# A change to a kernel

A Trainium2 kernel in Tile. Each change is traced through the code before it is run; then its result is given, and at the end why.

## The inputs

From the reference program:

~~~python
D_MODEL = 1024
BATCH = 1
SEQ = 512
DEPTH = 2
D_FF = 2816
PLE_DIM = 256
CONV_WIDTH = 3
CONV_CH = 512
S5_CH = 512
S5_GROUP = 16
S5_GROUPS = S5_CH // S5_GROUP
S5_STATE = 64
AB_IN = 3 * CONV_CH + S5_CH
N_HEADS = 8
HEAD_DIM = 128
N_KV_HEADS = 2
IDX_HEADS = 8
IDX_DIM = 64
TOPK_MAX = 256
Q_BLOCK = 128
C_SIZES = (N_HEADS * HEAD_DIM, N_KV_HEADS * HEAD_DIM, N_KV_HEADS * HEAD_DIM,
           IDX_HEADS * IDX_DIM, IDX_DIM, IDX_HEADS)
C_SPLITS = tuple(int(v) for v in np.cumsum(C_SIZES)[:-1])
C_IN = int(sum(C_SIZES))
ROPE_THETA = 500000.0
ROT_FRAC = 4
LN_EPS = 1e-5
DN_ALPHA = (2 * DEPTH) ** 0.25
DN_BETA = (8 * DEPTH) ** -0.25
N_EVEN = (DEPTH + 1) // 2
N_ODD = DEPTH // 2
kernel_name = 'hybrid_conv_s5_dsa_macaron_deepnorm'
~~~

The reference program's inputs, by name, type and shape:

~~~text
x: float32 [1, 512, 1024]
p: float32 [2, 1, 512, 256]
positions: int32 [1, 512]
ln_g: float32 [2, 3, 1024]
ln_b: float32 [2, 3, 1024]
ffn_w1: float32 [2, 2, 1024, 2816]
ffn_w3: float32 [2, 2, 1024, 2816]
ffn_w2: float32 [2, 2, 2816, 1024]
ple_w_proj: float32 [2, 256, 1024]
ple_w_gate: float32 [2, 1024, 1024]
ab_w_in: float32 [1, 1024, 2048]
ab_w_out: float32 [1, 1024, 1024]
conv_w: float32 [1, 3, 512]
s5_lam_re: float32 [1, 32, 64]
s5_lam_im: float32 [1, 32, 64]
s5_log_dt: float32 [1, 32]
s5_b_re: float32 [1, 32, 64, 16]
s5_b_im: float32 [1, 32, 64, 16]
s5_c_re: float32 [1, 32, 16, 64]
s5_c_im: float32 [1, 32, 16, 64]
s5_d: float32 [1, 512]
s5_w_glu: float32 [1, 512, 512]
s5_b_glu: float32 [1, 512]
c_w_in: float32 [1, 1024, 2120]
c_w_out: float32 [1, 1024, 1024]
~~~

## The kernel

This version passes the check below. Parts that the changes do not touch are left out, as marked.

~~~python
import math
from contextlib import ExitStack
import numpy as np
import concourse.bass as bass
import concourse.tile as tile
from concourse import mybir
from concourse._compat import with_exitstack
F = mybir.dt.float32
R = mybir.dt.float32r
I32 = mybir.dt.int32
AF = mybir.ActivationFunctionType
OP = mybir.AluOpType
P = 128
T = 512
HALF = T // 2
D = 1024
KD = D // P
FF = 2816
NF = FF // P
ALPHA = math.sqrt(2.0)
EPS = 1e-5
CHUNKS = ((0, 8), (8, 16), (16, 22))
TAIL = 4
WIDE = 1024
ROUND = 12582912.0
NEG = -3.0e38
TAKEN = -3.39e38
FAR = -1.0e30
TOPK = 128
WI_SCALE = 8 ** -0.5 * 64 ** -0.5
QK_SCALE = P ** -0.5
def short_parts(x, n):
    out = []
    for _ in range(n):
        m, e = math.frexp(x)
        part = math.ldexp(math.floor(m * 256), e - 8)
        out.append(part)
        x -= part
    return out + [float(np.float32(x))]
PI_PARTS = short_parts(math.pi, 4)
class Stream:
    LOAD, SPLIT = 6, 4
    def __init__(self, nc, ctx, tc, pieces):
        self.nc, self.pieces, self.n = nc, pieces, len(pieces)
        self.raw_pool = ctx.enter_context(tc.tile_pool(name="wraw", bufs=3))
        self.pool = ctx.enter_context(tc.tile_pool(name="wsplit", bufs=5))
        self.raw, self.got = {}, {}
        self.loaded = self.split = self.used = self.freed = 0
        self.lo_engine = nc.vector
    def _load(self):
        i = self.loaded
        t = self.raw[i] = self.raw_pool.tile([P, WIDE], F, name="wraw", tag="wraw")
        self.nc.sync.dma_start(t, self.pieces[i])
        self.loaded += 1
    def parts(self):
        return [self.pool.tile([P, WIDE], R, name=f"w{s}", tag=f"w{s}") for s in ("hi", "lo")]
    def cut(self, t, hi, lo):
        self.nc.scalar.copy(hi, t)
        self.lo_engine.tensor_sub(lo, t, hi.bitcast(F))
    def _split(self):
        i = self.split
        while self.loaded <= i:
            self._load()
        self.got[i] = self.parts()
        self.cut(self.raw.pop(i), *self.got[i])
        self.split += 1
    def half(self, i, h, split):
        c = slice(h * WIDE // 2, (h + 1) * WIDE // 2)
        if not split:
            if h == 0:
                self.raw[i] = self.raw_pool.tile([P, WIDE], F, name="wraw", tag="wraw")
                self.loaded += 1
            self.nc.sync.dma_start(self.raw[i][:, c], self.pieces[i][:, c])
            return
        if h == 0:
            self.got[i] = self.parts()
            self.split += 1
        self.cut(self.raw[i][:, c], *(x[:, c] for x in self.got[i]))
    def ahead(self):
        while self.loaded < min(self.n, self.freed + self.LOAD):
            self._load()
        while self.split < min(self.n, self.freed + self.SPLIT):
            self._split()
    def take(self):
        i = self.used
        while self.split <= i:
            self._split()
        self.used += 1
        return self.got.pop(i)
    def free(self, n=1):
        for _ in range(n):
            self.freed += 1
            self.ahead()
class Norm:
    def __init__(self, p, ln, h):
        self.p, self.ln, self.h = p, ln, h
        self.fwd, self.off = {}, {}
        self.st = p.work.tile([P, 2, 2, 6], F, name="lnst")
    def fwd_bank(self, q, c):
        if (q, c) not in self.fwd:
            self.fwd[q, c] = self.p.bank("L" if q == 0 else "D" if self.h and c else "U")
        return self.fwd[q, c]
    def transposes(self, js, qs=(0, 1)):
        p = self.p
        for q in qs:
            for j in js:
                t0 = self.h * HALF + q * P
                b = self.fwd_bank(q, j // 4)
                p.nc.tensor.transpose(b[:, (j % 4) * P:(j % 4 + 1) * P], p.u[:, j, t0:t0 + P], p.ident)
    def stats(self, c, qs=(0, 1)):
        for q in qs:
            self.p.nc.vector.bn_stats(self.st[:, q, c, :], self.fwd_bank(q, c))
    def variance(self):
        p, v = self.p, self.p.nc.vector
        self.mv = p.work.tile([P, 2, 2], F, name="lnmv")
        for q in range(2):
            v.bn_aggr(self.mv[:, q, :], self.st[:, q])
    def rstd(self):
        p, v, mv = self.p, self.p.nc.vector, self.mv
        n, y, z, m = (p.work.tile([P, 2], F, name=f"ln{s}") for s in "nyzm")
        v.tensor_scalar(n, mv[:, :, 1], EPS, None, op0=OP.add)
        v.tensor_scalar(y.bitcast(I32), n.bitcast(I32), 1, None, op0=OP.logical_shift_right)
        v.tensor_scalar(y.bitcast(I32), y.bitcast(I32), -1.0, float(0x5F3759DF), op0=OP.mult, op1=OP.add)
        v.tensor_scalar(n, n, -0.5, None, op0=OP.mult)
        for _ in range(3):
            for q in range(2):
                v.scalar_tensor_tensor(z[:, q:q + 1], y[:, q:q + 1], n[:, q:q + 1], y[:, q:q + 1],
                                       op0=OP.mult, op1=OP.mult)
            for q in range(2):
                v.scalar_tensor_tensor(y[:, q:q + 1], z[:, q:q + 1], 1.5, y[:, q:q + 1],
                                       op0=OP.add, op1=OP.mult)
        v.scalar_tensor_tensor(m, mv[:, :, 0], -1.0, y, op0=OP.mult, op1=OP.mult)
        self.ym = y, m
    def rows(self):
        p = self.p
        self.sc = [p.bank("U" if self.h == 0 else "L")[:, :HALF] for _ in range(2)]
        for i in (1, 0):
            for q in range(2):
                p.nc.tensor.transpose(self.sc[i][:, q * P:(q + 1) * P],
                                      self.ym[i][:, q:q + 1].to_broadcast([P, P]), p.ident)
    def part(self, jp):
        p = self.p
        js = slice(2 * jp, 2 * jp + 2)
        cols = slice(self.h * HALF, (self.h + 1) * HALF)
        return [x[:, js, cols] for x in (p.u, *p.x)]
    def offset(self, jp):
        p = self.p
        if jp % 2 == 0:
            t = p.work.tile([P, 2, T], F, name="lnt", tag="t4").rearrange("p s (q t) -> p s q t", q=2)
            self.off[jp], self.off[jp + 1] = t[:, 0], t[:, 1]
        for s in range(2):
            gam, bet = (p.lnw[:, self.ln, i, 2 * jp + s:2 * jp + s + 1] for i in range(2))
            p.nc.scalar.activation(self.off[jp][:, s], self.sc[1], AF.Identity, bias=bet, scale=gam)
    def scale(self, jp):
        p, v = self.p, self.p.nc.vector
        u = self.part(jp)[0]
        for s in range(2):
            gam = p.lnw[:, self.ln, 0, 2 * jp + s:2 * jp + s + 1]
            v.scalar_tensor_tensor(u[:, s], u[:, s], gam, self.sc[0], op0=OP.mult, op1=OP.mult)
    def out(self, jp):
        p = self.p
        u, hi, _ = self.part(jp)
        p.nc.vector.tensor_add(u, u, self.off.pop(jp))
        p.nc.scalar.copy(hi, u)
    def low(self, jp, engine=None):
        u, hi, lo = self.part(jp)
        (engine or self.p.nc.vector).tensor_sub(lo, u, hi.bitcast(F))
    def step(self, i):
        if i == 0:
            if self.h == 0:
                self.transposes((6, 7))
                self.stats(1)
            else:
                self.transposes((6, 7), (0,))
                self.transposes((4, 5, 6, 7), (1,))
                self.stats(1)
            self.variance()
        elif i == 3 + self.h:
            self.rows()
    def after(self, i):
        p, pool = self.p, self.p.nc.gpsimd
        if i == 0:
            if self.h:
                self.first.low(2)
            self.rstd()
            if self.h:
                self.first.low(3)
        i -= self.h
        if i == 3:
            self.offset(0)
            self.offset(1)
            self.scale(0)
            self.scale(1)
            self.out(0)
            if self.h:
                self.out(1)
            self.offset(2)
            self.low(0, None if self.h else pool)
        elif i == 4:
            self.offset(3)
            self.scale(2)
            if self.h == 0:
                self.out(1)
            else:
                self.low(1, pool)
        elif i == 5:
            if self.h == 0:
                self.low(1)
            self.scale(3)
            self.out(2)
            self.out(3)
        elif i == 6 and self.h:
            self.low(2)
            self.low(3)
class Program:
    def __init__(self, ctx, tc, a):
# ... lines 217 to 219 left out
        self.keep = ctx.enter_context(tc.tile_pool(name="keep", bufs=1))
        self.work = ctx.enter_context(tc.tile_pool(name="work", bufs=2))
        self.psum = ctx.enter_context(tc.tile_pool(name="psum", bufs=1, space=bass.MemoryType.PSUM))
        self.dram = ctx.enter_context(tc.tile_pool(name="dram", bufs=1, space=bass.MemoryType.DRAM))
        self.pairs = ctx.enter_context(tc.tile_pool(name="pairs", bufs=2))
        wts = a["wts"]
        pieces = [wts[i] for i in range(wts.shape[0])]
        self.ws = Stream(nc, ctx, tc, pieces)
        self.u = self.keep.tile([P, KD, T], F, name="u")
        self.ident = self.keep.tile([P, P], F, name="ident")
        self.lnw = self.keep.tile([P, 6, 2, KD], F, name="lnw")
        self.bgs = None
        self.pending = None
    def bank(self, tag):
        return self.psum.tile([P, T], F, name=tag, tag=tag, bufs={"U": 4, "D": 2, "L": 2}[tag])
    def pair(self):
        return tuple(self.pairs.tile([P, KD, T], R, name=f"x{s}", tag=f"x{s}") for s in "hl")
    def bg(self, n=1):
        for _ in range(n):
            if self.bgs is not None and next(self.bgs, self) is self:
                self.bgs = None
    def bg_all(self):
        while self.bgs is not None:
            self.bg()
    def mm(self, out, w, x, ks, xs, cols, first=True, last=True):
        (wh, wl), (xh, xl) = w, x
        n = len(ks)
        for i, (k, xk) in enumerate(zip(ks, xs)):
            s = slice(k * P, (k + 1) * P)
            for j, (p, q) in enumerate(((wh, xh), (wh, xl), (wl, xh))):
                self.nc.tensor.matmul(out, lhsT=p[:, s], rhs=q[:, xk, cols],
                                      start=first and i == 0 and j == 0,
                                      stop=last and i == n - 1 and j == 2)
    def token_major(self, out, w, n, t):
        per = KD // len(w)
        for k in range(KD):
            c = slice((k % per) * n, (k % per + 1) * n)
            xh, xl = (x[:, k, t * P:(t + 1) * P] for x in self.x)
            wh, wl = (x[:, c] for x in w[k // per])
            for j, (x, y) in enumerate(((xh, wh), (xh, wl), (xl, wh))):
                self.nc.tensor.matmul(out, lhsT=x, rhs=y, start=k == 0 and j == 0, stop=k == KD - 1 and j == 2)
    def whole(self):
        w = self.ws.take()
        b = self.bank("U")
        self.mm(b, w, self.x, range(KD), range(KD), slice(0, T))
        self.ws.free()
        return b
    def group(self, done):
        ws = self.ws
        w = [ws.take() for _ in range(4)]
        p = [self.bank("U") for _ in range(4)]
        for h in range(2):
            cols = slice(h * HALF, (h + 1) * HALF)
            step = 0
            for k0 in range(0, KD, 4):
                for m in range(0, 4, 2):
                    for k in range(k0, k0 + 4):
                        for q in (m, m + 1):
                            self.mm(p[q][:, cols], w[q], self.x, [k], [k], cols, k == 0, k == KD - 1)
                        if h == 0 and k % 2:
                            self.pending.step(step)
                            self.pending.after(step)
                            step += 1
                    if h and k0:
                        done(m, p[m:m + 2])
                        ws.free(2)
            ws.lo_engine = self.nc.vector
            ws.SPLIT = 4
    def group_whole(self, done):
        ws = self.ws
        w = [ws.take() for _ in range(4)]
        p = [self.bank("U") for _ in range(4)]
        for k in range(KD):
            for q in range(4):
                self.mm(p[q], w[q], self.x, [k], [k], slice(0, T), k == 0, k == KD - 1)
        ws.SPLIT = 4
        for m in range(0, 4, 2):
            done(m, p[m:m + 2])
            ws.free(2)
    def split_pair(self, pair, j, src, lo=None):
        nc = self.nc
        hi, low = pair
        nc.scalar.copy(hi[:, j, :], src)
        (lo or nc.gpsimd).tensor_sub(low[:, j, :], src, hi[:, j, :].bitcast(F))
    def begin(self):
        nc, ws = self.nc, self.ws
        self.x = self.pair()
        io = self.work.tile([P, P], I32, name="io", tag="t4")
        nc.gpsimd.iota(io, pattern=[[1, P]], base=0, channel_multiplier=-1)
        nc.vector.tensor_scalar(self.ident, io, 0.0, None, op0=OP.is_equal)
        b = self.bank("D")
        for _ in range(9):
            nc.tensor.matmul(b[:, :P], lhsT=self.ident, rhs=self.ident, start=True, stop=True)
        order = [(0, 0), 0, 1, 2, (0, 1), 3, 4, 5, (1, 0), (1, 1), 6, 7]
        for i in order:
            if isinstance(i, tuple):
                ws.half(*i, False)
            else:
                nc.sync.dma_start(self.u[:, i, :], self.a["x"][:, i, :])
        nc.scalar.dma_start(self.lnw, self.a["lnw"])
        for i in order:
            if isinstance(i, tuple):
                ws.half(*i, True)
            else:
                self.split_pair(self.x, i, self.u[:, i, :], nc.vector)
        ws.raw.clear()
        ws.ahead()
    def first_two(self, cut):
        ws = self.ws
        w = [ws.take() for _ in range(2)]
        b = [self.bank("U") for _ in range(2)]
        for k0, k1 in ((0, cut), (cut, KD)):
            for i in range(2):
                self.mm(b[i], w[i], self.x, range(k0, k1), range(k0, k1), slice(0, T), k0 == 0, k1 == KD)
        ws.free(2)
        return b
    def gate(self, pa, pb, g, i):
        nc = self.nc
        t = self.work.tile([P, 2, T], F, name="gt", tag="t4")
        nc.scalar.activation(t[:, 0], pa, AF.Silu)
        nc.vector.scalar_tensor_tensor(t[:, 1], t[:, 0], 0.5, pb, op0=OP.mult, op1=OP.mult)
        self.split_pair(g, i, t[:, 1])
    def ffn(self, ln, bg=0):
        ws = self.ws
        for c, (f0, f1) in enumerate(CHUNKS):
            g = self.pair()
            f = f0
            if c == 0 and ln:
                run = self.group if self.pending else self.group_whole
                run(lambda m, b: self.gate(b[0], b[1], g, m // 2))
                self.pending = None
                f += 2
            while f < f1:
                if f == 0 and ln == 0:
                    pa, pb = self.first_two(6)
                else:
                    pa = self.whole()
                    self.bg(bg)
                    pb = self.whole()
                self.bg(bg)
                self.gate(pa, pb, g, f - f0)
                f += 1
            n = f1 - f0
            if c < len(CHUNKS) - 1:
                for j in range(KD):
                    self.down(ws.take(), 0, g, range(n), j, c == 0)
                    ws.free()
                    self.bg(bg)
            else:
                self.bg_all()
                n -= TAIL
                per = KD // n
                for j in range(KD):
                    if j % per == 0:
                        w = ws.take()
                    self.down(w, (j % per) * n, g, range(n), j, False)
                    if j % per == per - 1:
                        ws.free()
                self.tail(g, n, ln)
    def down(self, w, k0, g, fs, j, first):
        d = self.bank("D")
        self.mm(d, w, g, range(k0, k0 + len(fs)), fs, slice(0, T))
        self.add_u(self.u[:, j, :], d, first)
    def add_u(self, u, d, first):
        if first:
            self.nc.vector.scalar_tensor_tensor(u, u, ALPHA, d, op0=OP.mult, op1=OP.add)
        else:
            self.nc.vector.tensor_add(u, u, d)
    def tail(self, g, g0, ln):
        ws, u = self.ws, self.u
        w = [ws.take() for _ in range(4)]
        ws.lo_engine = self.nc.gpsimd
        ws.SPLIT = 5
        ws.ahead()
        lns = [Norm(self, ln, h) for h in range(2)]
        lns[1].first = lns[0]
        for h in range(2):
            cols = slice(h * HALF, (h + 1) * HALF)
            if h == 1:
                self.x = self.pair()
            for jp in range(4):
                d = self.bank("D")
                for s in range(2):
                    o = d[:, s * HALF:(s + 1) * HALF]
                    self.mm(o, w[jp], g, range(s * TAIL, (s + 1) * TAIL), range(g0, g0 + TAIL), cols)
                    if h == 1:
                        lns[0].step(2 * jp + s)
                        if jp + s == 0:
                            lns[0].after(0)
                uu = u[:, 2 * jp:2 * jp + 2, cols]
                self.add_u(uu, d.rearrange("p (s t) -> p s t", s=2), False)
                if h == 0 and jp:
                    lns[0].transposes((2 * jp - 2, 2 * jp - 1))
                    if jp == 2:
                        lns[0].stats(0)
                elif jp >= 2:
                    if jp == 2:
                        lns[1].transposes(range(4))
                        lns[1].stats(0)
                    else:
                        lns[1].transposes((4, 5), (0,))
                if h == 1:
                    if jp:
                        lns[0].after(jp + 2)
                    ws.free()
        self.pending = lns[1]
    def exp_of(self, pool, out, x, shape):
        v = self.nc.vector
        n, r, e = (pool.tile(shape, F, name=f"ex{s}", tag=f"e{s}") for s in "nre")
        c = pool.tile(shape, F, name="exc", tag="ec")
# ... lines 430 to 446 left out
    def sin_cos(self, pool, sin, cos, x, shape):
        v = self.nc.vector
        n, r, q, s = (pool.tile(shape, F, name=f"sc{s}", tag=f"e{s}") for s in "nrec")
        src = x
# ... lines 451 to 482 left out
    def cmul(self, pool, out, a, b, shape, tag):
        v = self.nc.vector
        t = pool.tile(shape, F, name="cm", tag=tag)
# ... lines 486 to 490 left out
        t = pool.tile(shape, F, name="cm", tag=tag)
# ... lines 492 to 496 left out
    def s5_setup(self, es):
        nc, a = self.nc, self.a
        v = nc.vector
        pool = es.enter_context(self.tc.tile_pool(name="s5set", bufs=1))
        S = [P, 16]
        big = [pool.tile([P, 4096], F, name=f"big{i}", tag=f"big{i}") for i in range(2)]
        prm = pool.tile([P, 3, 16], F, name="prm")
        bc = pool.tile([P, 4, 16, 16], F, name="bc")
# ... lines 505 to 507 left out
        t = {k: pool.tile(S, F, name=f"s5{k}") for k in
# ... lines 509 to 535 left out
        self.s5r = self.keep.tile(S, F, name="s5r")
# ... lines 537 to 541 left out
        e = [[pool.tile(S, F, name=f"e{i}{s}") for s in "ri"] for i in range(2)]
        def square(out, x):
            v.tensor_mul(out[0], x[0], x[0])
            v.tensor_mul(t["x"], x[1], x[1])
            v.tensor_sub(out[0], out[0], t["x"])
            v.scalar_tensor_tensor(out[1], x[0], 2.0, x[1], op0=OP.mult, op1=OP.mult)
# ... lines 548 to 576 left out
        packs = self.s5d = [self.dram.tile([P, 3584], F, name=f"s5d{i}") for i in range(4)]
# ... lines 578 to 582 left out
        C = [P, 16, 16]
        ca = [x[:, :, None].to_broadcast(C) for x in (t["ar"], t["ai"])]
        cf = [x[:, :, None].to_broadcast(C) for x in (t["fr"], t["fi"])]
        bb = [[pool.tile(C, F, name=f"bb{i}{s}") for s in "ri"] for i in range(2)]
        b0 = [pool.tile([P, 16, 32], F, name=f"b0{s}") for s in "ri"]
# ... lines 588 to 591 left out
        yield
        def diagonal(dst, src, sign=None):
            for half in range(2):
                rows = slice(64 * half, 64 * half + 64)
                o = dst[rows, :, 16 * half:16 * half + 16]
                if sign is None:
                    v.tensor_copy(o, src[rows])
                else:
                    v.tensor_scalar(o, src[rows], sign, None, op0=OP.mult)
# ... lines 601 to 611 left out
        SB = big[0].rearrange("p (f r q s) -> p f r q s", f=4, r=2, q=4)
# ... lines 613 to 622 left out
        CB = big[1].rearrange("p (r i t c) -> p r i t c", r=2, i=16, t=4)
        nc.gpsimd.memset(big[1], 0.0)
        cc = [[pool.tile(C, F, name=f"bb{i}{s}") for s in "ri"] for i in range(2)]
        c0 = [pool.tile([P, 16, 32], F, name=f"c0{s}") for s in "ri"]
# ... lines 627 to 645 left out
        KB = big[0][:, :2048].rearrange("p (f q s) -> p f q s", f=4, q=4)
        nc.gpsimd.memset(KB, 0.0)
        skip = pool.tile([P, 16], F, name="skip")
# ... lines 649 to 675 left out
    def mixer_ab(self, ln):
        nc, ws, a = self.nc, self.ws, self.a
        v = nc.vector
        es = ExitStack()
        pool = es.enter_context(self.tc.tile_pool(name="ab", bufs=1))
        small = pool.tile([P, 16], F, name="small")
        nc.gpsimd.dma_start(small, a["abs"])
        bglu, cw = small[:, 0:4], small[:, 4:16].rearrange("p (c j) -> p c j", j=3)
        ut = [pool.tile([P, 4, P], F, name=f"ut{f}") for f in range(4)]
        us, z = {}, {}
        Y = self.pair()
        packs = {}
        def load(f):
            packs[f] = pool.tile([P, 3584], F, name="pack", tag="pack", bufs=2)
            nc.sync.dma_start(packs[f], self.s5d[f])
        load(0)
        load(1)
        def have_u(m, b):
            for i in range(2):
                us[m + i] = pool.tile([P, 4, P], F, name="us", tag="uz", bufs=4)
                nc.scalar.copy(us[m + i], b[i].rearrange("p (k t) -> p t k", t=4))
            if m == 0:
                along(0)
        def along(f):
            x = us.pop(f)
            turn_steps(lambda q, t: (ut[f][32 * t:32 * t + 32, q, :], x[32 * q:32 * q + 32, t, :]))
        def turn_steps(pair):
            for q in range(4):
                for t in range(4):
                    (nc.scalar.copy if t % 2 else nc.vector.tensor_copy)(*pair(q, t))
        self.group(have_u)
        self.pending = None
        hz = {}
        def states(f):
            pk = packs[f]
            SB = pk[:, 1024:2048].rearrange("p (r q s) -> p r q s", r=2, q=4)
            b = [self.bank("D") for _ in range(2)]
            uu = ut[f]
            for r in range(2):
                for q in range(4):
                    nc.tensor.matmul(b[r][:, q * P:(q + 1) * P], lhsT=SB[:, r, q, :], rhs=uu[:, q, :],
                                     start=True, stop=True)
            c, s = pk[:, 0:512], pk[:, 512:1024]
            t1 = self.work.tile([P, 2, T], F, name="m1", tag="t4")
            t2 = self.work.tile([P, 2, T], F, name="m2", tag="t4")
            zz = pool.tile([P, 2, T], F, name="zz")
            v.tensor_mul(t1[:, 0], b[0], c)
            v.tensor_mul(t1[:, 1], b[1], s)
            nc.gpsimd.tensor_add(zz[:, 0], t1[:, 0], t1[:, 1])
            v.tensor_mul(t2[:, 0], b[1], c)
            v.tensor_mul(t2[:, 1], b[0], s)
            nc.gpsimd.tensor_sub(zz[:, 1], t2[:, 0], t2[:, 1])
            for r in range(2):
                for q in range(4):
                    x = zz[:, r, q * P:(q + 1) * P]
                    v.tensor_tensor_scan(x, self.s5r[:, 4 * f + q:4 * f + q + 1].to_broadcast([P, P]), x, 0.0,
                                         op0=OP.mult, op1=OP.add)
            h = pool.tile([P, 2, 4, P + 2], F, name="hz", tag="hz", bufs=2)
            hz[f] = h
            nc.gpsimd.memset(h[:, :, :, 0:1], 0.0)
            t1 = self.work.tile([P, 2, T], F, name="m1", tag="t4")
            t2 = self.work.tile([P, 2, T], F, name="m2", tag="t4")
            v.tensor_mul(t1[:, 0], zz[:, 0], c)
            nc.gpsimd.tensor_mul(t1[:, 1], zz[:, 1], s)
            nc.gpsimd.tensor_mul(t2[:, 0], zz[:, 0], s)
            v.tensor_mul(t2[:, 1], zz[:, 1], c)
            t1, t2 = (t.rearrange("p r (q k) -> p r q k", q=4) for t in (t1, t2))
            v.tensor_sub(h[:, 0, :, 1:P + 1], t1[:, 0], t1[:, 1])
            nc.gpsimd.tensor_add(h[:, 1, :, 1:P + 1], t2[:, 0], t2[:, 1])
        def output(f):
            pk = packs.pop(f)
            CB = pk[:, 2048:3072].rearrange("p (r q s) -> p r q s", r=2, q=4)
            KB = pk[:, 3072:3584].rearrange("p (q s) -> p q s", q=4)
            b = self.bank("L")
            h = hz.pop(f)
            for q in range(4):
                o = b[:, q * P:(q + 1) * P]
                nc.tensor.matmul(o, lhsT=KB[:, q], rhs=ut[f][:, q], start=True, stop=False)
                for r in range(2):
                    nc.tensor.matmul(o, lhsT=CB[:, r, q], rhs=h[:, r, q, 0:P], start=False, stop=r == 1)
            y = self.work.tile([P, 4, P], F, name="y", tag="t4")
            nc.scalar.activation(y.rearrange("p q k -> p (q k)"), b, AF.Gelu_apprx_tanh)
            z[f] = pool.tile([P, T], F, name="z", tag="uz", bufs=4)
            zf = z[f].rearrange("p (k t) -> p t k", t=4)
            turn_steps(lambda q, t: (zf[32 * q:32 * q + 32, t, :], y[32 * t:32 * t + 32, q, :]))
            self.split_pair(Y, 4 + f, z[f])
            if f + 2 < 4:
                load(f + 2)
        conv = {}
        def hc(ct):
            b = self.whole()
            conv[ct] = pool.tile([P, T], F, name="hc")
            nc.scalar.copy(conv[ct], b)
        def gc(ct):
            b = self.whole()
            uu = pool.tile([P, T + 2], F, name="uu")
            vv = pool.tile([P, T], F, name="vv")
            nc.gpsimd.memset(uu[:, 0:2], 0.0)
            v.tensor_mul(uu[:, 2:], conv[ct], b)
            conv[ct] = vv
            v.tensor_scalar(vv, uu[:, 0:T], cw[:, ct, 0:1], None, op0=OP.mult)
            for j in (1, 2):
                v.scalar_tensor_tensor(vv, uu[:, j:j + T], cw[:, ct, j:j + 1], vv, op0=OP.mult, op1=OP.add)
        def gb(ct):
            b = self.whole()
            vv = conv.pop(ct)
            v.tensor_mul(vv, vv, b)
            self.split_pair(Y, ct, vv)
        plan = [(hc, 0), (along, 1), (states, 0), (along, 2), (gc, 0), (along, 3), (states, 1), (gb, 0), (hc, 1),
                (output, 0), (gc, 1), (output, 1), (gb, 1), (states, 2), (hc, 2), (gc, 2), (states, 3), (gb, 2),
                (hc, 3), (output, 2), (gc, 3), (output, 3), (gb, 3)]
        for f, i in plan:
            f(i)
        banks = []
        for i in range(2):
            w = ws.take()
            for s in range(2):
                b = self.bank("U")
                self.mm(b, w, Y, range(4 * s, 4 * s + 4), range(4, 8), slice(0, T))
                banks.append(b)
            ws.free()
        for f in range(4):
            t = self.work.tile([P, 2, T], F, name="gl", tag="t4")
            nc.scalar.activation(t[:, 0], banks[f], AF.Sigmoid, bias=bglu[:, f:f + 1])
            v.tensor_mul(t[:, 1], t[:, 0], z[f])
            self.split_pair(Y, 4 + f, t[:, 1])
        for j in range(KD):
            if j % 2 == 0:
                w = ws.take()
            self.down(w, (j % 2) * 4, Y, range(4), j, True)
            if j % 2:
                ws.free()
        self.tail(Y, 4, ln)
        es.close()
    def rope_setup(self, pool):
        nc, a = self.nc, self.a
        v = nc.vector
        S = [P, T]
        cst = pool.tile([P, 4], F, name="ropec")
        nc.gpsimd.dma_start(cst, a["ropec"])
        pi = pool.tile(S, I32, name="posi", tag="er")
        nc.gpsimd.dma_start(pi, bass.AP(tensor=a["pos"].tensor, offset=a["pos"].offset, ap=[[0, P], [1, T]]))
        yield
        pf = pool.tile(S, F, name="posf")
        v.tensor_copy(pf, pi)
        yield
        ang = pool.tile(S, F, name="ang")
# ... lines 823 to 829 left out
    def turn(self, x, adder=None):
        nc = self.nc
        sin, cos = self.rope[1]
        sh = self.work.tile([P, 2, T], F, name="sh", tag="t4")
        nc.vector.stream_shuffle(sh[:, 0], x, [r ^ 8 if r < 16 else r for r in range(32)])
        nc.vector.tensor_mul(sh[:, 0], sh[:, 0], sin)
        adder = adder or nc.gpsimd
        adder.tensor_mul(sh[:, 1], x, cos)
        adder.tensor_add(x, sh[:, 0], sh[:, 1])
    def mixer_dsa(self, ln):
        nc, ws = self.nc, self.ws
        v = nc.vector
        es = ExitStack()
        pool = es.enter_context(self.tc.tile_pool(name="dsa", bufs=1))
        qi = pool.tile([P, 4, T], F, name="qi", tag="wide", bufs=2)
        ki = pool.tile([P, T], F, name="ki")
        q = pool.tile([P, 8, T], F, name="q")
        k = pool.tile([P, 2, T], F, name="k")
        vs = pool.tile([P, 4, 2 * P], F, name="vs")
        wi = pool.tile([P, 4, 8], F, name="wi")
        bias = [pool.tile([P, (i + 1) * P], F, name=f"bias{i}") for i in range(4)]
# ... lines 851 to 853 left out
        def have(dst, b):
            nc.scalar.copy(dst, b)
            self.turn(dst)
# ... lines 857 to 861 left out
        wt = self.work.tile([8, T], F, name="wt", tag="t4")
        nc.scalar.activation(wt, b[64:72], AF.Copy, scale=WI_SCALE)
        self.turn(ki, v)
        ws.lo_engine = nc.gpsimd
        def weights_in():
            b = self.bank("L")
            for t in range(4):
                nc.tensor.transpose(b[:, 8 * t:8 * t + 8], wt[:, t * P:(t + 1) * P], self.ident[:8, :8])
            nc.scalar.copy(wi, b[:, :32].rearrange("p (t h) -> p t h", h=8))
        def values_in(ts):
            for t in ts:
                b = self.bank("U")
                self.token_major(b[:, :256], wv, 256, t)
                nc.scalar.copy(vs[:, t], b[:, :256])
        def index(i):
            n = (i + 1) * P
            sc = bias[i]
            for h in range(8):
# ... lines 880 to 883 left out
                r = pool.tile([P, T], F, name="relu", bufs=4)
# ... lines 885 to 891 left out
        m8 = {i: pool.tile([P, 8], F, name=f"m8{i}") for i in (1, 2, 3)}
        def choose(n, tiles):
            for _ in range(n):
                for i in tiles:
                    v.max(m8[i], bias[i])
                for i in tiles:
                    v.match_replace(bias[i], in_to_replace=m8[i], in_values=bias[i], imm_value=TAKEN)
        turned = {}
        def head(dst, part, g):
            w = ws.take()
            b = self.bank("U")
            for i in range(KD):
                self.mm(b, w, self.x, [i], [i], slice(0, T), i == 0, i == KD - 1)
                if i == KD - 1:
                    ws.free()
                    if part == 0:
                        turned[g] = self.work.tile([P, 2, T], F, name="tr", tag="t4")
                    nc.scalar.copy(dst, b)
                    nc.scalar.copy(turned[g][32 * part:32 * part + 32, 0], b[:32])
                yield
        def run(part):
            for _ in part:
                pass
        def turn_heads(dsts, g):
            sin, cos = self.rope[0]
            x = turned.pop(g)
            r = slice(0, 32 * len(dsts))
            sh = self.work.tile([P, 2, T], F, name="sh", tag="t4")
            v.stream_shuffle(sh[r, 0], x[r, 0], [(i + 16) % 32 for i in range(32)])
            v.tensor_mul(sh[r, 0], sh[r, 0], sin[r])
            v.tensor_mul(sh[r, 1], x[r, 0], cos[r])
            for i, d in enumerate(dsts):
                q4 = slice(32 * i, 32 * i + 32)
                nc.gpsimd.tensor_add(d[:32], sh[q4, 0], sh[q4, 1])
# ... lines 926 to 940 left out
        def chosen(i):
            v.tensor_scalar(bias[i], bias[i], -3.2e38, FAR, op0=OP.is_gt, op1=OP.mult)
# ... lines 943 to 949 left out
        O = self.pair()
        pr = {}
        def other_heads():
            for h in (5, 6, 7):
                yield from head(q[:, h], h - 4, 1)
# ... lines 955 to 968 left out
        def score(i, g, r):
            n = (i + 1) * P
            if r == 0:
                pr[i, g] = [pool.tile([P, 4, T], F, name="pt", tag="wide", bufs=2)]
                pr[i, g] += [pool.tile([P, 4], F, name=x, bufs=2) for x in ("mx", "sm")]
# ... lines 974 to 981 left out
        def normal(i, g, r0):
            pt, _, s = pr[i, g]
            v.reciprocal(s[:, r0:r0 + 2], s[:, r0:r0 + 2])
            for r in (r0, r0 + 1):
                x = pt[:, r, :(i + 1) * P]
                v.tensor_scalar(x, x, s[:, r:r + 1], None, op0=OP.mult)
        o, tt = {}, {}
        def turn_back(i, g, c):
            if c > i:
                return
            b = self.bank("L")
            for r in range(4):
                nc.tensor.transpose(b[:, r * P:(r + 1) * P], pr[i, g][0][:, r, c * P:(c + 1) * P], self.ident)
            tt[c] = pool.tile([P, T], F, name="relu", bufs=4)
            (nc.scalar.copy if c % 2 or g + i < 3 else v.tensor_copy)(tt[c], b)
        def values(i, g, c):
            if c > i:
                return
            if c == 0:
                o[i, g] = self.bank("D")
            nc.tensor.matmul(o[i, g], lhsT=vs[:, c, g * P:(g + 1) * P], rhs=tt.pop(c), start=c == 0, stop=c == i)
        def done(i, g):
            pr.pop((i, g))
            oo = [x[:, 4 * g:4 * g + 4, i * P:(i + 1) * P] for x in O]
            b = o.pop((i, g)).rearrange("p (r t) -> p r t", r=4)
            nc.scalar.copy(oo[0], b)
            v.tensor_sub(oo[1], b, oo[0].bitcast(F))
        def step(s, last, fills, rounds=(0,) * 5, late=False, turn=False):
            def fill(i):
                for _ in range(fills[i]):
                    next(filler, None)
                for _ in range(rounds[i]):
                    next(rest, None)
            S = (lambda r: score(*s, r)) if s else lambda r: None
            N = (lambda r: normal(*s, r)) if s else lambda r: None
            B = (lambda c: turn_back(*last, c)) if last else lambda c: None
            V = (lambda c: values(*last, c)) if last else lambda c: None
            S(0)
            S(1)
            fill(0)
            B(0)
            S(2)
            B(1)
            fill(1)
            if turn:
                turn_heads([q[:, h] for h in range(4, 8)], 1)
            V(0)
            if not late:
                S(3)
            B(2)
            N(0)
            fill(2)
            V(1)
            B(3)
            fill(3)
            V(2)
            V(3)
            if last:
                done(*last)
            if late:
                S(3)
            N(2)
            fill(4)
        def last_rounds():
            for i in range(11):
                choose(1, (3,) if i else (2, 3))
                if i in (0, 10):
                    chosen(3 if i else 2)
                yield
        filler, rest = other_heads(), last_rounds()
        step((0, 0), None, (2, 2, 3, 4, 2), (0, 1, 1, 0, 1))
        step((1, 0), (0, 0), (2, 2, 3, 2, 2), (0, 1, 1, 1, 0))
        filler = project(0)
        step((2, 0), (1, 0), (0, 0, 0, 0, 3), (0, 0, 0, 0, 1), turn=True)
        step((0, 1), (2, 0), (2, 2, 0, 2, 3), (0, 1, 1, 0, 0))
        step((1, 1), (0, 1), (4, 2, 2, 1, 2), (0, 1, 0, 0, 0))
        step((2, 1), (1, 1), (1, 3, 1, 0, 0), (0, 1, 0, 0, 0))
        step((3, 0), (2, 1), (2, 1, 2, 2, 0))
        filler = project(1)
        step((3, 1), (3, 0), (0, 0, 0, 0, 8), late=True)
        step(None, (3, 1), (2, 3, 3, 3, 3))
        for _ in filler:
            pass
        ws.lo_engine = v
        self.tail(O, 4, ln)
        es.close()
    def embed_load(self, layer, es):
        nc = self.nc
        pool = es.enter_context(self.tc.tile_pool(name=f"ple{layer}", bufs=1))
        pt = pool.tile([P, 2, T], F, name="pt")
        nc.gpsimd.dma_start(pt, self.a["p"][layer])
        self.pp_raw = pt
        self.pp_in = tuple(pool.tile([P, 2, T], R, name=f"p{s}") for s in "hl")
        self.pp = pool.tile([P, KD, T], F, name="pp")
    def embed_split(self):
        for j in range(2):
            self.split_pair(self.pp_in, j, self.pp_raw[:, j])
        yield
    def embed(self, last):
        nc, ws = self.nc, self.ws
        v = nc.vector
        for j in range(KD):
            if j % 4 == 0:
                w = ws.take()
            b = self.bank("U")
            self.mm(b, w, self.pp_in, range((j % 4) * 2, (j % 4) * 2 + 2), range(2), slice(0, T))
            if j % 4 == 3:
                ws.free()
            self.pending.step(j)
            nc.scalar.copy(self.pp[:, j], b)
            self.pending.after(j)
        self.pending = None
        ws.SPLIT, ws.lo_engine = 4, v
        new = None if last else self.pair()
        banks = self.first_two(4)
        for j in range(KD):
            if j > 1:
                w = ws.take()
            if j == 4 and not last:
                ws.SPLIT = 5
            t = self.work.tile([P, 2, T], F, name="pl", tag="t4")
            for cols in ([slice(0, HALF), slice(HALF, T)] if last and j == KD - 1 else [slice(0, T)]):
                if j < 2:
                    b = banks[j]
                else:
                    b = self.bank("U")
                    self.mm(b[:, cols], w, self.x, range(KD), range(KD), cols)
                u = self.u[:, j, cols]
                nc.scalar.activation(t[:, 0, cols], b[:, cols], AF.Sigmoid)
                v.tensor_mul(t[:, 1, cols], t[:, 0, cols], self.pp[:, j, cols])
                v.tensor_add(u, u, t[:, 1, cols])
                if last:
                    nc.sync.dma_start(self.a["out"][:, j, cols], u)
            if j > 1:
                ws.free()
            if not last:
                self.split_pair(new, j, self.u[:, j], v)
        self.x = new
def tiles_of(w):
    k, m = w.shape
    return list(w.reshape(k // P, P, m // P, P).transpose(2, 1, 0, 3).reshape(m // P, P, k))
def cut_rows(w, k0, k1):
    k, m = w.shape
    n = 8 // (k1 - k0)
    w = w.reshape(k // P, P, m // P, P)[k0:k1].transpose(1, 2, 0, 3)
    return [w[:, j:j + n].reshape(P, 1024) for j in range(0, m // P, n)]
def pieces_ffn(w1, w3, w2):
    out = []
    a = [tiles_of(w) for w in (w1, w3)]
    for c, (f0, f1) in enumerate(CHUNKS):
        for f in range(f0, f1):
            out += [a[0][f], a[1][f]]
        if c < len(CHUNKS) - 1:
            out += cut_rows(w2, f0, f1)
        else:
            out += cut_rows(w2, f0, f1 - TAIL) + cut_rows(w2, f1 - TAIL, f1)
    return out
def pieces_ab(w_in, w_glu, w_out):
    t = tiles_of(w_in)
    out = t[12:16]
    for c in range(4):
        out += [t[c], t[8 + c], t[4 + c]]
    return out + cut_rows(w_glu, 0, 4) + cut_rows(w_out, 0, 4) + cut_rows(w_out, 4, 8)
def pieces_ple(wp, wg):
    return cut_rows(wp, 0, 2) + tiles_of(wg)
def features(x):
    t, d = x.shape
    return np.ascontiguousarray(x.T.reshape(d // P, P, t).transpose(1, 0, 2))
def s5_layout(lam_re, lam_im, log_dt, b_re, b_im, c_re, c_im):
    def states(x):
        return x.reshape(16, P).T
    prm = np.stack([states(lam_re), states(lam_im), states(np.repeat(log_dt[:, None], 64, 1))], 1)
    bc = [x.reshape(16, P, 16).transpose(1, 0, 2) for x in (b_re, b_im)]
    bc += [x.transpose(0, 2, 1).reshape(16, P, 16).transpose(1, 0, 2) for x in (c_re, c_im)]
    return np.ascontiguousarray(prm), np.ascontiguousarray(np.stack(bc, 1))
def pieces_dsa(w_in, w_out):
    def rows(w):
        return w.reshape(-1, P, w.shape[1]).transpose(1, 0, 2).reshape(P, -1)
    key = np.zeros((D, P), np.float32)
    key[:, :72] = w_in[:, 2048:2120]
    out = tiles_of(w_in[:, 1536:2048]) + tiles_of(key)
    out += [rows(w_in[:512, 1280:1536]), rows(w_in[512:, 1280:1536])]
    out += tiles_of(w_in[:, 1024:1280]) + tiles_of(w_in[:, :1024])
    return out + cut_rows(w_out, 0, 4) + cut_rows(w_out, 4, 8)
def columns(x):
    return x.reshape(-1, P).T
def rope_constants():
    out = np.zeros((P, 4), np.float32)
    for i, (dim, size) in enumerate(((32, 32), (16, 64))):
        half = dim // 2
        inv = (500000.0 ** (-np.arange(0, dim, 2, dtype=np.float32) / dim)).astype(np.float32)
        for at in range(0, P, size):
            out[at:at + dim, i] = np.concatenate([inv, inv])
            out[at:at + half, 2 + i] = -1.0
            out[at + half:at + dim, 2 + i] = 1.0
    return out
@with_exitstack
def trunk(ctx, tc, a):
# ... lines 1180 to 1193 left out
    pool = es.enter_context(tc.tile_pool(name="rope", bufs=1))
    p.rope = [[pool.tile([P, T], F, name=f"rope{i}{s}") for s in "sc"] for i in range(2)]
    tmp = ExitStack()
    p.bgs = p.rope_setup(tmp.enter_context(tc.tile_pool(name="ropetmp", bufs=1)))
# ... lines 1198 to 1207 left out
def device_inputs(z):
# ... lines 1209 to 1223 left out
    return {
        "wts": np.stack(pieces), "x": features(z["x"][0]),
        "p": np.stack([features(z["p"][i, 0]) for i in range(2)]), "pos": c(z["positions"][0].astype(np.int32)),
        "lnw": c(lnw), "abs": c(small), "s5p": s5p, "s5d": c(np.tile(z["s5_d"][0].reshape(16, 32).T, (4, 1))), "s5bc": s5bc, "ropec": rope_constants(),
    }
def kernel(**inputs):
# ... lines 1230 to 1233 left out
    a = {n: nc.dram_tensor(n, x.shape, mybir.dt.from_np(x.dtype), kind="ExternalInput").ap()
         for n, x in arrays.items()}
    a["out"] = nc.dram_tensor("out", (P, KD, T), F, kind="ExternalOutput").ap()
# ... lines 1237 to 1242 left out
~~~

## The check

Each version is built for the chip and then run in the instruction-level simulator with its race detector on. The run must end, and the outputs must be finite and agree with the reference within bounds. A version can fail by a data race, a semaphore race, a deadlock, NaN or inf, wrong values, a read of memory that it has not written, or a refusal by the build. The simulator fills memory that was never written with NaN and refuses most reads of bytes that still belong to an earlier tile. Tile gives a tile its slot at its first write; tiles of one tag take their slots in the order in which the code first writes them, while other ready work may be reordered; a deadlock over slots is found when the kernel is built.

## Change 1, to the kernel above

~~~diff
--- before.py
+++ after.py
@@ -123,12 +123,9 @@
         v.tensor_scalar(y.bitcast(I32), y.bitcast(I32), -1.0, float(0x5F3759DF), op0=OP.mult, op1=OP.add)
         v.tensor_scalar(n, n, -0.5, None, op0=OP.mult)
         for _ in range(3):
-            for q in range(2):
-                v.scalar_tensor_tensor(z[:, q:q + 1], y[:, q:q + 1], n[:, q:q + 1], y[:, q:q + 1],
-                                       op0=OP.mult, op1=OP.mult)
-            for q in range(2):
-                v.scalar_tensor_tensor(y[:, q:q + 1], z[:, q:q + 1], 1.5, y[:, q:q + 1],
-                                       op0=OP.add, op1=OP.mult)
+            v.tensor_mul(z, y, y)
+            v.tensor_mul(z, z, n)
+            v.scalar_tensor_tensor(y, z, 1.5, y, op0=OP.add, op1=OP.mult)
         v.scalar_tensor_tensor(m, mv[:, :, 0], -1.0, y, op0=OP.mult, op1=OP.mult)
         self.ym = y, m
     def rows(self):
@@ -162,9 +159,9 @@
         u, hi, _ = self.part(jp)
         p.nc.vector.tensor_add(u, u, self.off.pop(jp))
         p.nc.scalar.copy(hi, u)
-    def low(self, jp, engine=None):
+    def low(self, jp):
         u, hi, lo = self.part(jp)
-        (engine or self.p.nc.vector).tensor_sub(lo, u, hi.bitcast(F))
+        self.p.nc.vector.tensor_sub(lo, u, hi.bitcast(F))
     def step(self, i):
         if i == 0:
             if self.h == 0:
@@ -178,7 +175,6 @@
         elif i == 3 + self.h:
             self.rows()
     def after(self, i):
-        p, pool = self.p, self.p.nc.gpsimd
         if i == 0:
             if self.h:
                 self.first.low(2)
@@ -195,14 +191,14 @@
             if self.h:
                 self.out(1)
             self.offset(2)
-            self.low(0, None if self.h else pool)
+            self.low(0)
         elif i == 4:
             self.offset(3)
             self.scale(2)
             if self.h == 0:
                 self.out(1)
             else:
-                self.low(1, pool)
+                self.low(1)
         elif i == 5:
             if self.h == 0:
                 self.low(1)
@@ -230,6 +226,7 @@
         self.lnw = self.keep.tile([P, 6, 2, KD], F, name="lnw")
         self.bgs = None
         self.pending = None
+        self.late = []
     def bank(self, tag):
         return self.psum.tile([P, T], F, name=tag, tag=tag, bufs={"U": 4, "D": 2, "L": 2}[tag])
     def pair(self):
@@ -263,6 +260,7 @@
         b = self.bank("U")
         self.mm(b, w, self.x, range(KD), range(KD), slice(0, T))
         self.ws.free()
+        self.lows()
         return b
     def group(self, done):
         ws = self.ws
@@ -296,11 +294,16 @@
         for m in range(0, 4, 2):
             done(m, p[m:m + 2])
             ws.free(2)
-    def split_pair(self, pair, j, src, lo=None):
-        nc = self.nc
+    def split_pair(self, pair, j, src, now=False):
         hi, low = pair
-        nc.scalar.copy(hi[:, j, :], src)
-        (lo or nc.gpsimd).tensor_sub(low[:, j, :], src, hi[:, j, :].bitcast(F))
+        self.nc.scalar.copy(hi[:, j, :], src)
+        self.late.append((low[:, j, :], src, hi[:, j, :].bitcast(F)))
+        if now:
+            self.lows()
+    def lows(self):
+        for out, src, hi in self.late:
+            self.nc.vector.tensor_sub(out, src, hi)
+        self.late = []
     def begin(self):
         nc, ws = self.nc, self.ws
         self.x = self.pair()
@@ -321,7 +324,7 @@
             if isinstance(i, tuple):
                 ws.half(*i, True)
             else:
-                self.split_pair(self.x, i, self.u[:, i, :], nc.vector)
+                self.split_pair(self.x, i, self.u[:, i, :], True)
         ws.raw.clear()
         ws.ahead()
     def first_two(self, cut):
@@ -360,6 +363,7 @@
                 self.gate(pa, pb, g, f - f0)
                 f += 1
             n = f1 - f0
+            self.lows()
             if c < len(CHUNKS) - 1:
                 for j in range(KD):
                     self.down(ws.take(), 0, g, range(n), j, c == 0)
@@ -388,7 +392,6 @@
     def tail(self, g, g0, ln):
         ws, u = self.ws, self.u
         w = [ws.take() for _ in range(4)]
-        ws.lo_engine = self.nc.gpsimd
         ws.SPLIT = 5
         ws.ahead()
         lns = [Norm(self, ln, h) for h in range(2)]
@@ -721,10 +724,10 @@
             zz = pool.tile([P, 2, T], F, name="zz")
             v.tensor_mul(t1[:, 0], b[0], c)
             v.tensor_mul(t1[:, 1], b[1], s)
-            nc.gpsimd.tensor_add(zz[:, 0], t1[:, 0], t1[:, 1])
+            v.tensor_add(zz[:, 0], t1[:, 0], t1[:, 1])
             v.tensor_mul(t2[:, 0], b[1], c)
             v.tensor_mul(t2[:, 1], b[0], s)
-            nc.gpsimd.tensor_sub(zz[:, 1], t2[:, 0], t2[:, 1])
+            v.tensor_sub(zz[:, 1], t2[:, 0], t2[:, 1])
             for r in range(2):
                 for q in range(4):
                     x = zz[:, r, q * P:(q + 1) * P]
@@ -736,12 +739,12 @@
             t1 = self.work.tile([P, 2, T], F, name="m1", tag="t4")
             t2 = self.work.tile([P, 2, T], F, name="m2", tag="t4")
             v.tensor_mul(t1[:, 0], zz[:, 0], c)
-            nc.gpsimd.tensor_mul(t1[:, 1], zz[:, 1], s)
-            nc.gpsimd.tensor_mul(t2[:, 0], zz[:, 0], s)
+            v.tensor_mul(t1[:, 1], zz[:, 1], s)
+            v.tensor_mul(t2[:, 0], zz[:, 0], s)
             v.tensor_mul(t2[:, 1], zz[:, 1], c)
             t1, t2 = (t.rearrange("p r (q k) -> p r q k", q=4) for t in (t1, t2))
             v.tensor_sub(h[:, 0, :, 1:P + 1], t1[:, 0], t1[:, 1])
-            nc.gpsimd.tensor_add(h[:, 1, :, 1:P + 1], t2[:, 0], t2[:, 1])
+            v.tensor_add(h[:, 1, :, 1:P + 1], t2[:, 0], t2[:, 1])
         def output(f):
             pk = packs.pop(f)
             CB = pk[:, 2048:3072].rearrange("p (r q s) -> p r q s", r=2, q=4)
@@ -786,6 +789,7 @@
                 (hc, 3), (output, 2), (gc, 3), (output, 3), (gb, 3)]
         for f, i in plan:
             f(i)
+        self.lows()
         banks = []
         for i in range(2):
             w = ws.take()
@@ -799,6 +803,7 @@
             nc.scalar.activation(t[:, 0], banks[f], AF.Sigmoid, bias=bglu[:, f:f + 1])
             v.tensor_mul(t[:, 1], t[:, 0], z[f])
             self.split_pair(Y, 4 + f, t[:, 1])
+        self.lows()
         for j in range(KD):
             if j % 2 == 0:
                 w = ws.take()
@@ -1076,10 +1081,11 @@
     def embed_split(self):
         for j in range(2):
             self.split_pair(self.pp_in, j, self.pp_raw[:, j])
-        yield
+            yield
     def embed(self, last):
         nc, ws = self.nc, self.ws
         v = nc.vector
+        self.lows()
         for j in range(KD):
             if j % 4 == 0:
                 w = ws.take()
@@ -1115,7 +1121,7 @@
             if j > 1:
                 ws.free()
             if not last:
-                self.split_pair(new, j, self.u[:, j], v)
+                self.split_pair(new, j, self.u[:, j], True)
         self.x = new
 def tiles_of(w):
     k, m = w.shape
~~~

### Trace

1. Hunks in order.
- `rstd`: three [P,2] vector ops replace four one-column ops on y, z, n.
- `low` and `after`: the engine argument and the locals `p, pool` go.
- `__init__`: adds `self.late = []`. `whole`: adds `self.lows()` after `ws.free()`.
- `split_pair`: hi copy at once, lo subtraction stored in `late`. `lows` issues the stored ones on VectorE.
- `begin`, `embed`: pass True. `ffn`: flush before the down products. `tail`: no GpSimd lo engine.
- `states`: five GpSimd ops on zz, t1, t2, h move to VectorE.
- `mixer_ab`: flush after the plan and after the GLU loop (tag t4, work pool bufs=2). `embed_split`: yields inside its loop. `embed`: flush at the start.

2. Newton step. Before: z = (y·n)·y, then y = (z+1.5)·y, with n already −0.5·var. After: z = y·y, z = z·n, then `scalar_tensor_tensor(y, z, 1.5, y, op0=OP.add, op1=OP.mult)`. These agree up to rounding. All operands are fp32 [P,2] starting at partition 0, so two SBUF inputs share a start quadrant, as the Trainium skill's VectorE page asks. In-place z and y have identical input and output patterns. y holds the seed written through its I32 view of the same tile. Each read-after-write goes through a tile that Tile tracks, so it gets its wait.

3. Do leftover names break `after`? Its body uses `self.first`, `self.offset`, `self.scale`, `self.out`, `self.low`; neither `p` nor `pool` occurs after the edit. All printed `low` calls give one argument. Closed.

4. `split_pair` callers. `begin` and `embed` pass True, and each lo is issued immediately on VectorE, as before. The others default to deferral. Question: does any consumer of a low half come before the flush in trace order? If so, Tile would see the read before the write and the matmul would take unwritten bytes.

5. FFN, first trips. For ln == 0, f=0: `first_two(6)` reads `self.x`, whose lows `begin` flushed. `gate` stores (g.lo[0], t[:,1], g.hi[0]). At f=1, `pa = self.whole()` issues matmuls on `self.x` and then `lows()`, writing g.lo[0]. A middle trip holds one entry between gate and the next whole. At f=7 the entry outlives the loop, and `self.lows()` after `n = f1 - f0` flushes it before `self.down(...)` reads g. Chunks (8,16) and (16,22) end the same way; `tail(g, ...)` follows the last flush.

6. FFN with group. `done` runs at m=0 and m=2, only in `if h and k0`, so two gates store entries with two t4 tiles, exactly bufs=2. The Norm offsets using t4 are traced in h == 0, earlier. The third gate (f=2) follows two `whole()` calls, and the first has flushed both. `group_whole` gives the same count. No entry crosses into a third t4 tile here.

7. `mixer_ab` plan. `gb(0)` stores vv (bufs=1 by default), then `hc(1)` calls `whole` and flushes. `output(0)` stores z[0], then `gc(1)` flushes before allocating its vv. `output(1)` is flushed by `gb(1)`; `gb(1)` by `hc(2)`, before `gc(2)` writes vv; `gb(2)` by `hc(3)`; `output(2)` by `gc(3)`; `output(3)` by `gb(3)`'s `whole`; `gb(3)` by the new flush after the plan. The GLU matmuls reading Y chunks 4 to 7 come after it. z[f] stays live until the GLU multiply.

8. GLU loop. f=0: t0 takes slot 0, f=1: t1 takes slot 1, f=2: the activation needs slot 0. But the subtraction reading t0 is traced only after f=3, by `self.lows()`. Question: is this a cycle? t0 is released once its multiply, hi copy and subtraction are done. sub0 needs `tensor_mul(t[:,1], ...)` of f=0, the copy to Y.hi[:,4], and the earlier matmul reads of Y.lo[:,4]. None of these needs t2 or t3: f=2 writes Y.hi[:,6], a disjoint slice.

9. So the dependency graph is acyclic: act2 waits for t0's release, which waits for sub0, which waits only on f=0 work. In strict trace order VectorE would meet mul2 before sub0 and stall. Tile however may place other ready work ahead of an instruction awaiting a slot where no fixed order forbids it, and the first writes of one tag keep their order. sub0 is not a first write of t4, and its inputs are ready while act2 is parked. Then t2 takes slot 0; sub1 likewise frees slot 1 for t3. This corrects the deadlock that step 8 suggests, though it leans on that freedom and on slice-wise dependencies.

10. The following `down` products read Y chunks 4 to 7 after `self.lows()`, so values are complete. The lo writes cover slices written once in `output`, and the GLU matmul reads are ordered before them as traced write-after-read pairs. The WAR wait costs time only.

11. `states`. zz, t1, t2 and h are SBUF fp32 tiles at partition 0, legal on VectorE. Products reading b[0] and b[1] keep one PSUM input with the SBUF table. Operand order of subtraction and addition is unchanged. h's zero column is still set by the GpSimd memset, and columns 1 to 128 by VectorE ops before `output` reads 0:P. Tile orders the memset against the matmul.

12. `embed_split`. Entry j=0 may sit in `late` while other generator steps or downs run; its source `pp_raw` is a bufs=1 tile that nothing printed rewrites. `bg_all` finishes the generator before `tail`, possibly after the chunk's flush, but `embed` calls `self.lows()` before the first matmul on `pp_in`. The extra yield changes pacing only. `trunk` is left out, so when its pools close is not judged.

13. `tail`. Without the GpSimd line, lo cuts stay on whatever `lo_engine` is, VectorE by `Stream.__init__` or `ws.lo_engine = v`. The DSA mixer still sets GpSimd and resets it before its tail. `SPLIT = 5` against five wsplit slots is unchanged. No tile sizes grow.

14. Weighing: lows all precede their readers, arithmetic is equivalent, and operands are legal. The riskiest access is the delayed read of `t[:, 1]` across four t4 tiles in two slots. It is closed by `self.lows()` after the loop depending only on each tile's own f, which lets the scheduler hoist it. If it were not hoisted, the build would report a deadlock, so that is the runner-up. The forecast is a pass, with moderate confidence.

Verdict before the run: it passes the check (chance of passing: 69 in 100).

### Result

The version deadlocked.

~~~text
DeadlockException: Deadlock detected!
Tile wraw_4282 (needed by I-4283, InstDMACopy from kernel.py::53) is waiting for a slot of tag 'wraw' (without tag= or offset=, a tile's tag is its name) of pool 'wraw' (bufs=3); all of that tag's slots are held by wraw_4162, wraw_4194, wraw_4248.
Tile gl_4208 (needed by I-4209, InstActivation from kernel.py::803) is waiting for a slot of tag 't4' of pool 'work' (bufs=2); all of that tag's slots are held by gl_4200, gl_4204.
Tile D_4254 (needed by I-4255, InstMatmult from kernel.py::247) is waiting for a slot of tag 'D' (without tag= or offset=, a tile's tag is its name) of pool 'psum' (bufs=2); all of that tag's slots are held by D_4220, D_4234.
If the tiles on a line above must be live at the same time, raise bufs= for their tag or give some of them another tag.
  line 1243, in kernel: with tile.TileContext(nc) as tc:
~~~

## Trying a fix

Step 8 suspected this deadlock; step 9 wrongly dismissed it. The `t4` line concerns the GLU loop: `gl_4200` and `gl_4204`, the tiles of f=0 and f=1, hold both slots, and `gl_4208`, f=2, waits in I-4209. The change makes `split_pair` only store the subtraction that reads `t[:, 1]`; `self.lows()` issues all four after the loop, behind the multiplies of f=2 and f=3 on VectorE, which need slots those subtractions free. The hoisting that step 9 relied on did not happen. The `D` and `wraw` lines concern the products and weight cuts traced later. A repair must issue each tile's subtraction before the code asks for its slot again. Flushing in each trip, before the next entry is stored, does so and keeps the deferral; the other printed deferrals flush in time.

~~~diff
--- before.py
+++ after.py
@@ -803,4 +803,5 @@
             nc.scalar.activation(t[:, 0], banks[f], AF.Sigmoid, bias=bglu[:, f:f + 1])
             v.tensor_mul(t[:, 1], t[:, 0], z[f])
+            self.lows()
             self.split_pair(Y, 4 + f, t[:, 1])
         self.lows()
~~~

Trip f=1 now issues the subtraction of f=0 after its own multiply and before f=2 asks for a slot; trip f=2 does the same for f=1. At most one entry is pending when the next tile is first written, which fits two slots. The existing flush after the loop covers f=3 before the products read it. No tile grows. The remaining risk is a later fault hidden by this one, perhaps around a left-out caller of `split_pair`. Chance of passing: 86 in 100.

The patched version passed the check.

The run confirms that the cycle over the GLU tiles is gone and that no other printed deferral fails the check; the patched version was not run on a chip. The patch cures the fault. It gives up only the batching of the first three subtractions after the loop. Two wordings were off. "A repair must" is too strong, since the message also offers "raise bufs=". The `wraw` line names a load, `InstDMACopy`, not a cut.

## Why change 1 failed

The rule combines `bufs=2` in the code with the message: a third tile of the tag waits until every use of an earlier one has finished. In this kernel, having its inputs ready did not get a stored subtraction ahead of the VectorE work traced before it. Before the change `split_pair` issued each subtraction at once, on GpSimd, so each tile's last reader was traced before the next tile of the loop was asked for.

On a chip. The build stops while the instructions are being ordered, so no program exists and nothing reaches a chip.

The trace in hindsight. Step 8 found the place and the right tile count. Step 9 went wrong: "Then t2 takes slot 0; sub1 likewise frees slot 1 for t3". That ready work may be reordered was taken as a promise that it would be. The printed order was enough for a warning: four tiles share two slots, so the build depended wholly on a hoist. Step 14 repeated the error in "It is closed by `self.lows()` after the loop" and kept the deadlock only as runner-up.

Step 10 is also false: `self.down(w, (j % 2) * 4, Y, range(4), j, True)` reads Y chunks 0 to 3. Chunks 4 to 7 are read afterwards, through `self.tail(Y, 4, ln)`. Its conclusion stands, since both come after the flush, in the patched version too.

To carry over. When a change defers the last reader of a rotating tile to a flush after a loop, count the tiles of its tag first written before the flush against `bufs`. If more are needed, do not rely on the scheduler hoisting the deferred reads.
